# Two transformer blocks with memory attention, gated convolution, feed-forward and expert layers

A Trainium2 kernel in raw Bass, and a series of changes to it. Each change is traced through the code, then its result is given.

Most weights stream through one numbered sequence of tiles. SP loads each tile into one of two `raw` slots, ACT copies it into a rounded `w_hi` slot, DVE subtracts to form `w_lo`, and PE multiplies with three matmuls per block into one of two `psT` slots. `OWN` names the engine, ACT or DVE, that evacuates each tile; PE's `begin` waits on `lo_done` and on the `emptied` counts of the tile two places back. Norms and attention stand between the tile phases, a 31-tap convolution on DVE runs inside the gates phase, and the feed-forward and expert phases are grouped loops; many of these share `pool` chunks. Order between the engines comes from explicit semaphore counts, with `Tile` and `Tally` working out the values inside hardware loops.

## The inputs

The reference program's inputs, by name, type and shape:

~~~text
x: float32 [1, 256, 2048]
mem: float32 [1, 256, 2048]
mix_norm_g: float32 [1, 2048]
mem_norm_g: float32 [1, 2048]
w_in: float32 [1, 2048, 12288]
gate_b: float32 [1, 6144]
conv_w: float32 [1, 31, 1024]
conv_b: float32 [1, 1024]
conv_ln_g: float32 [1, 1024]
conv_ln_b: float32 [1, 1024]
w_conv_out: float32 [1, 1024, 2048]
rel_bias: float32 [1, 16, 513]
w_attn_out: float32 [1, 1024, 2048]
w_mem_kv: float32 [1, 2048, 2048]
w_mem_out: float32 [1, 1024, 2048]
w_o: float32 [1, 2048, 2048]
ffn_norm_g: float32 [1, 2048]
w_up: float32 [1, 2048, 11264]
ffn_conv_w: float32 [1, 3, 11264]
ffn_conv_b: float32 [1, 11264]
w_down: float32 [1, 5632, 2048]
final_norm_g: float32 [2048]
c_2: float32 [1, 2048]
rel_bias_2: float32 [32, 32]
router_w_2: float32 [2048, 16]
router_bias_2: float32 [16]
norm1_g_2: float32 [1, 2048]
norm2_g_2: float32 [1, 2048]
ada_w_2: float32 [1, 2048, 12288]
ada_b_2: float32 [1, 12288]
w_in_2: float32 [1, 2048, 5144]
nsa_pe_k_2: float32 [1, 32, 64]
nsa_pe_v_2: float32 [1, 32, 64]
nsa_cmp_w1_k_2: float32 [1, 2048, 128]
nsa_cmp_w2_k_2: float32 [1, 128, 64]
nsa_cmp_w1_v_2: float32 [1, 2048, 128]
nsa_cmp_w2_v_2: float32 [1, 128, 64]
sinks_2: float32 [1, 8]
mix_norm_g_2: float32 [1, 4, 512]
w_out_2: float32 [1, 2048, 2048]
exp_w_gate_2: float32 [1, 16, 2048, 512]
exp_w_up_2: float32 [1, 16, 2048, 512]
exp_w_down_2: float32 [1, 16, 512, 2048]
final_g_2: float32 [2048]
~~~

## The kernel

This version passes the check below. Parts that the changes do not touch are left out, as marked.

~~~python
from contextlib import ExitStack, contextmanager
import numpy as np
import concourse.bass as bass
from concourse import mybir
F32 = mybir.dt.float32
F32R = mybir.dt.float32r
U32 = mybir.dt.uint32
ALU = mybir.AluOpType
ACT = mybir.ActivationFunctionType
AX = mybir.AxisListType
P = 128
S = 256
D = 2048
DC = D // P
HALF = D // 2
HC = HALF // P
TAPS = 31
PAD = TAPS - 1
DFF = 5632
FC = DFF // P
G1 = FC // 4
NE = 16
EPS = 1e-6
NEG = -1e30
NCMP = (S - 32) // 16 + 1
RAW = 2
SPL = 4
AHEAD = SPL - 1
POOLC = 75
PHASES = [("km", HC, "A"), ("vm", HC, "A"), ("qm", HC, "A"), ("q", HC, "A"), ("k", HC, "A"),
# ... lines 31 to 34 left out
def owners():
    own = ""
    for _, n, who in PHASES:
        if who:
            own += who * n
        else:
            own += "A" * 8 + "AAAADDDDAAAA" * (n // 12 - 1) + "DDDD"
    return own
OWN = owners()
NT = len(OWN)
BASE = {}
_at = 0
for _name, _n, _ in PHASES:
    BASE[_name] = _at
    _at += _n
PARAMS = [("mem_norm_g", 16), ("mix_norm_g", 16), ("ffn_norm_g", 16), ("final_norm_g", 16),
          ("norm1_g", 16), ("norm2_g", 16), ("mix2_g", 16), ("final2_g", 16), ("gate_b", 48),
          ("conv_b", 8), ("ln_g", 8), ("ln_b", 8), ("ada_b", 96), ("c", 16),
          ("fconv_w", 3 * 88), ("fconv_b", 88), ("conv_w", TAPS * 8)]
PCOL = {}
_at = 0
for _name, _n in PARAMS:
    PCOL[_name] = (_at, _n)
    _at += _n
NPAR = _at
class Tile:
    def __init__(self, k, i=None, n=0, body=None):
        self.k, self.i, self.n, self.body = k, i, n, k if body is None else body
    def __add__(self, m):
        return Tile(self.k + m, self.i, self.n, self.body)
    def plus(self, value, slope):
        return value if self.i is None else value + slope * self.i
    def count(self):
        return self.plus(self.k + 1, self.n)
    def emptied(self, who):
        if self.i is None:
            return OWN[:max(self.k + 1, 0)].count(who)
        each = OWN[self.body:self.body + self.n].count(who)
        return OWN[:self.k + 1 + self.n].count(who) - each + each * self.i
class Tally:
    def __init__(self, sem):
        self.sem, self.n, self.i, self.per = sem, 0, None, 0
    def value(self):
        return self.n if self.i is None else self.n + self.per * self.i
    def add(self, ins):
        ins.then_inc(self.sem, 1)
        self.n += 1
        return self.value()
    @contextmanager
    def loop(self, i, per, rounds):
        self.i, self.per, began = i, per, self.n
        yield
        assert self.n - began == per, (self.n - began, per)
        self.i, self.n = None, began + per * rounds
def wait(eng, sem, value):
    if not isinstance(value, int) or value > 0:
        eng.wait_ge(sem, value)
KV_ORDER = [0, 4, 1, 5, 2, 6, 3, 7]
MEM_UNITS = [dict(kind="mem", q=2 * h, k=2 * h, v=2 * h) for h in range(4)]
LOCAL_UNITS = [dict(kind="local", q=h // 2, half=h % 2, k=h // 2, v=h // 2, head=h) for h in range(16)]
# ... lines 95 to 110 left out
SECOND_UNITS = second_units()
ALL_UNITS = MEM_UNITS + LOCAL_UNITS + SECOND_UNITS
def bias_dmas(unit):
    return {"mem": 0, "cmp": 0, "local": 4}.get(unit["kind"], 2)
def bias_total(u):
    return sum(bias_dmas(x) for x in ALL_UNITS[u % 2:u + 1:2])
NORMS = [("mem", 16), ("x", 16), ("lnmean", 8), ("lnvar", 8), ("ffn", 16), ("final", 16),
         ("norm1", 16), ("mixa", 4), ("mixb", 4), ("mixc", 4), ("mixd", 4), ("norm2", 16), ("final2", 16)]
NORM_AT = {n: k for k, (n, _) in enumerate(NORMS)}
# ... lines 120 to 127 left out
SPLITS = [("mem", 16), ("x", 16), ("oa", 8), ("om", 8), ("cv", 8), ("merged", 16), ("ffn", 16),
# ... lines 129 to 133 left out
def split_end(name):
    return sum(SPLIT_AT[name])
ADA_STEPS = {2: 1, 3: 2, 4: 3, 5: 4, 8: 5, 9: 6, 10: 7, 11: 8}
def build(nc, tiles, ada_tiles, x_d, mem_d, params_d, rel_rev, onehot_d, maskrow_d, ident_d,
          cmpmask_d, tab_d, sinks_d, rbias_d, router_d, gd_d, w1_d, w2_d, pe_d, grp_d, out, fbias_d, comb_d):
    with ExitStack() as ctx:
        def sb(name, shape, dt=F32):
            return ctx.enter_context(nc.sbuf_tensor(name, shape, dt))
        def ps(name, shape):
            return ctx.enter_context(nc.psum_tensor(name, shape, F32))
        def sem(name):
            return ctx.enter_context(nc.semaphore(name))
# ... lines 146 to 172 left out
        L = {n: sem(f"loaded_{n}") for n in
# ... lines 174 to 185 left out
        W = {n: sem(n) for n in names}
        bias_landed = [sem(f"bias_landed{i}") for i in range(2)]
        ada_landed = [sem(f"ada_landed{i}") for i in range(2)]
        def pc(name, j=None, n=1):
            at, width = PCOL[name]
            if j is None:
                return par[:, at:at + width]
            return par[:, at + j:at + j + n] if isinstance(j, int) else par[:, bass.ds(j + at, n)]
        def chunks(a, n):
            return pool[:, a:a + n, :]
        def flat(a, n):
            return pool[:, a:a + n, :].rearrange("p c s -> p (c s)")
        X, MEMX, KM, VM = 0, 16, 32, 40
        QM, Q, CV = 48, 56, 64
        K, V = 16, 24
        SQ = 64
        SQLN = 48
        GLU = 44
        B0, B1, B2 = 0, 16, 32
        H = 32
        ADA, ADACC = 0, 16
        US, YS, HF = 20, 25, 48
        PRE = 0
        Q2, K2, V2, W1, KP = 0, 16, 48, 64, 30
        SC1, SC2 = 0, 60
        Y, COMB, ES = 0, 16, 52
        GDRAW, RRAW = 60, 60
# ... lines 213 to 215 left out
        def one(name, src, c):
            return cv[:, c, :] if name in ("cv", "lnvar") else pool[:, src + c, :]
        us = flat(US, 5)[:, 0:4 * (S + 2)].rearrange("p (c s) -> p c s", c=4)
        _cols = [0]
        def col(n):
            _cols[0] += n
            return small[:, _cols[0] - n:_cols[0]]
# ... lines 223 to 235 left out
        def gate_col(part, qt, j):
            return gd[:, 24 * qt + j:24 * qt + j + 1]
        block = ctx.enter_context(nc.Block())
        @block.sync
        def _(sp):
            def load_tile(t):
                wait(sp, lo_done, (t + -RAW).count())
                sp.dma_start(raw[:, t.k % RAW, :], tiles[t.k if t.i is None else t.i * t.n + t.k])\
                    .then_inc(landed[t.k % RAW], 16)
# ... lines 245 to 249 left out
            for g in range(4):
                sp.wait_ge(W["final_ready"], 4 * g + 4)
                sp.dma_start(out[:, 4 * g:4 * g + 4, :], chunks(H + 4 * g, 4)).then_inc(W["output_stored"], 16)
            sp.wait_ge(W["output_stored"], 64)
        @block.scalar
        def _(act):
            def split(t):
                if t.i is None and t.k >= NT:
                    return
                wait(act, used, (t + -SPL).count())
                act.wait_ge(landed[t.k % RAW], t.plus(16 * (t.k // RAW + 1), 16 * (t.n // RAW)))
                nc.scalar.activation(w_hi[:, t.k % SPL, :], raw[:, t.k % RAW, :], ACT.Copy).then_inc(hi_done, 1)
            def sums(t, n=S):
                act.wait_ge(used, t.count())
                return psT[:, t.k % 2, 0:n]
            def linear(name, n, dest, scale, first=0):
                with act.Fori(0, n // 4) as i:
                    for k in range(4):
                        t = Tile(BASE[name] + first + k, i, 4)
                        split(t + AHEAD)
                        nc.scalar.activation(pool[:, bass.ds(i * 4 + (dest + k), 1), :], sums(t), ACT.Copy,
                                             scale=scale).then_inc(emptied["A"], 1)
            def others(name, n):
                with act.Fori(0, n // 4) as i:
                    for k in range(4):
                        split(Tile(BASE[name] + k, i, 4) + AHEAD)
            def norm(name, src, sq=SQ):
                n = dict(NORMS)[name]
                for g in range(n // 4):
                    at = SQ_AT[name] + g
                    wait(act, W["sums_part"], at - 1)
                    nc.scalar.activation(chunks(sq + 4 * (at % 2), 4), (cv[:, 4 * g:4 * g + 4, :] if name == "lnvar" else chunks(src + 4 * g, 4)),
                                         ACT.Square).then_inc(W["squares_ready"], 1)
                act.wait_ge(W["variance_ready"], NORM_AT[name] + 1)
                nc.scalar.activation(var[:, :], var[:, :], ACT.Sqrt).then_inc(W["std_ready"], 1)
            def hi(name, src, dst, bias=None, pre=None):
                for c in range(SPLIT_AT[name][1]):
                    if pre:
                        act.wait_ge(W["normed_ready"], PRE_AT[pre] + c + 1)
                    nc.scalar.activation(a_hi[:, dst + c, :], one(name, src, c), ACT.Identity,
                                         bias=zero if bias is None else bias[:, c:c + 1])\
                        .then_inc(W["act_hi_ready"], 1)
            def attend(units, at, scratch):
                n = len(units)
                for u in range(n + 2):
# ... lines 295 to 309 left out
                    if u >= 2:
                        v = u - 2
                        unit, slot = units[v], (at + v) % 2
                        act.wait_ge(W["probs_transposed"], at + v + 1)
                        wait(act, W["pv_ready"], at + v - 1)
                        dst = flat(scratch + 4 + 2 * slot, 2)
                        if unit["kind"] == "cmp":
# ... lines 317 to 343 left out
            with act.Fori(0, HC // 2) as i:
                for k in range(4):
                    t = Tile(BASE["glu"] + k, i, 4)
                    split(t + AHEAD)
                    if k % 2 == 0:
                        act.wait_ge(W["conv_in"], 2 * i + (k // 2 + 1))
                    nc.scalar.activation(pool[:, GLU + k, :], sums(t), ACT.Copy if k % 2 else ACT.Sigmoid)\
                        .then_inc(emptied["A"], 1)
            act.wait_ge(W["head_out"], 20)
            act.wait_ge(W["conv_in"], 2 + HC)
            with act.Fori(0, 4) as i:
                for k in range(12):
                    t = Tile(BASE["gates"] + k, i, 12)
                    split(t + AHEAD)
                    nc.scalar.activation(pool[:, bass.ds(12 * i + k, 1), :], sums(t), ACT.Sigmoid,
                                         bias=pc("gate_b", 12 * i + k)).then_inc(emptied["A"], 1)
            hi("oa", Q, 8)
            hi("om", QM, 0)
# ... lines 362 to 376 left out
            others("wo", DC)
            act.wait_ge(emptied["D"], OWN[:BASE["ffn"]].count("D"))
            norm("ffn", H)
            act.wait_ge(used, BASE["ffn"])
            hi("ffn", PRE, 0, pre="ffn")
            def ffn_up(t, g, half, row):
                for k in range(4):
# ... lines 384 to 389 left out
                    nc.scalar.activation(pool[:, YS + k, :], src, ACT.Identity, scale=row("fconv_w", 2 * 88 + f),
                                         bias=row("fconv_b", f)).then_inc(emptied["A"], 1)
                    if k % 2:
                        act.wait_ge(W["taps_done"], 8 * g + (4 * half + k + 1))
                        nc.scalar.activation(pool[:, YS + k, :], pool[:, YS + k, :], ACT.Silu)\
                            .then_inc(W["silu_done"], 1)
            def expert_up(t, g, half, row):
                for k in range(4):
                    split(t + k + AHEAD)
                    if k % 2 == 0:
                        act.wait_ge(W["pairs_read"], 4 * g + (4 * G1 + 2 * half + k // 2 + 1))
                    nc.scalar.activation(pool[:, ES + k, :], sums(t + k), ACT.Copy if k % 2 else ACT.Silu)\
                        .then_inc(emptied["A"], 1)
            def hidden_hi(t, g, before):
                act.wait_ge(W["pairs_read"], 4 * g + (4 * before + 6))
                act.wait_ge(used, t.count())
                nc.scalar.activation(h_hi[:, :, :], chunks(HF, 4), ACT.Copy).then_inc(W["hidden_hi"], 1)
            def groups(name, up, n, before):
                b = BASE[name]
                for half in range(2):
                    up(Tile(b + 4 * half), 0, half, pc)
                hidden_hi(Tile(b + 7), 0, before)
                with act.Fori(0, n - 1) as i:
                    t = Tile(b + 8, i, 12)
                    up(t, i + 1, 0, pc)
                    for k in range(4):
                        split(t + 4 + k + AHEAD)
                    up(t + 8, i + 1, 1, pc)
                    hidden_hi(t + 11, i + 1, before)
                for k in range(4):
                    split(Tile(b + 12 * n - 4 + k) + AHEAD)
            act.wait_ge(L["par"], 16)
            nc.scalar.activation(cact[:, :], pc("c"), ACT.Silu).then_inc(W["c_act"], 1)
            groups("ffn", ffn_up, G1, 0)
            act.wait_ge(emptied["D"], OWN[:BASE["q2"]].count("D"))
            norm("final", H)
            act.wait_ge(W["normed_ready"], PRE_AT["norm1"])
# ... lines 427 to 433 left out
            hflat = h_hi[:, :, :].rearrange("p c s -> p (c s)")
            nc.scalar.activation(hflat[:, 0:384], flat(GDRAW, 2)[:, 0:384], ACT.Copy).then_inc(W["gd_hi"], 1)
            for k in range(4):
                t = Tile(BASE["mixed2"] + k)
                split(t + AHEAD)
                nc.scalar.activation(pool[:, V2 + 8 + k, :], sums(t), ACT.Copy).then_inc(emptied["A"], 1)
            act.wait_ge(W["gd_sums"], 1)
            nc.scalar.activation(gd, psO[:, 0:48], ACT.Sigmoid).then_inc(W["gd_ready"], 1)
# ... lines 442 to 451 left out
            others("wout", DC)
            act.wait_ge(emptied["D"], OWN[:BASE["moe"]].count("D"))
            norm("norm2", H)
            act.wait_ge(used, BASE["moe"])
            hi("norm2", PRE, 0, bias=mod[:, 48:64], pre="norm2")
            act.wait_ge(L["router"], 16)
            nc.scalar.activation(hflat[:, 0:256], flat(RRAW, 1)[:, 0:256], ACT.Copy).then_inc(W["router_hi"], 1)
            act.wait_ge(W["router_sums"], 1)
            nc.scalar.activation(aff, psO[:, 0:32], ACT.Sigmoid).then_inc(W["affinity"], 1)
            act.wait_ge(W["combine_tr"], 1)
            nc.scalar.activation(pool[0:NE, RRAW + 2, :], psP[0:NE, 0:S], ACT.Copy).then_inc(W["combine_copied"], 1)
            groups("moe", expert_up, NE, G1)
            act.wait_ge(W["first_out"], DC)
            norm("final2", H)
        @block.tensor
        def _(pe):
            def begin(t):
                pe.wait_ge(lo_done, t.count())
                for who in "AD":
                    wait(pe, emptied[who], (t + -2).emptied(who))
            def three(ps_out, w, x_hi, x_lo, k, first, last):
                slot = w.k % SPL
                wh, wl = w_hi[:, slot, k * P:k * P + P], w_lo[:, slot, k * P:k * P + P]
                nc.tensor.matmul(ps_out, wh, x_hi, start=first, stop=False)
                nc.tensor.matmul(ps_out, wh, x_lo, start=False, stop=False)
                return nc.tensor.matmul(ps_out, wl, x_hi, start=False, stop=last)
            def feature_major(t):
                begin(t)
                for k in range(DC):
                    last = three(psT[:, t.k % 2, 0:S], t, a_hi[:, k, :], a_lo[:, k, :], k, k == 0, k == DC - 1)
                last.then_inc(used, 1)
            def token_major(t):
                begin(t)
                slot = t.k % SPL
                for tt in range(2):
                    dst = psT[:, t.k % 2, tt * P:tt * P + P]
                    for k in range(DC):
                        xh, xl = a_hi[:, k, tt * P:tt * P + P], a_lo[:, k, tt * P:tt * P + P]
                        wh, wl = w_hi[:, slot, k * P:k * P + P], w_lo[:, slot, k * P:k * P + P]
                        nc.tensor.matmul(dst, xh, wh, start=k == 0, stop=False)
                        nc.tensor.matmul(dst, xh, wl, start=False, stop=False)
                        last = nc.tensor.matmul(dst, xl, wh, start=False, stop=k == DC - 1)
                last.then_inc(used, 1)
            def half_width(t, a):
                begin(t)
                for n in range(2):
                    for k in range(HC):
                        last = three(psT[:, t.k % 2, n * S:n * S + S], t, a_hi[:, a + k, :], a_lo[:, a + k, :],
                                     HC * n + k, k == 0, k == HC - 1)
                last.then_inc(used, 1)
            def down(t):
                begin(t)
                for n in range(4):
                    for k in range(4):
                        last = three(psT[:, t.k % 2, n * S:n * S + S], t, h_hi[:, k, :], h_lo[:, k, :],
                                     4 * n + k, k == 0, k == 3)
                last.then_inc(used, 1)
            def tiles_of(name, n, multiply, *args):
                peeled = 4 if name in ("km", "ya") else 0
                for k in range(peeled):
                    multiply(Tile(BASE[name] + k), *args)
                with pe.Fori(0, (n - peeled) // 4) as i:
                    for k in range(4):
                        multiply(Tile(BASE[name] + peeled + k, i, 4), *args)
            def norm(name, sq=SQ):
                n = dict(NORMS)[name]
                wait(pe, W["variance_ready"], NORM_AT[name])
                for g in range(n // 4):
                    at = SQ_AT[name] + g
                    pe.wait_ge(W["squares_ready"], at + 1)
                    for c in range(4):
                        last = nc.tensor.matmul(psN, ones[:, :], pool[:, sq + 4 * (at % 2) + c, :],
                                                start=g == 0 and c == 0, stop=g == n // 4 - 1 and c == 3)
                    last.then_inc(W["sums_part"], 1)
            def outs_before(units, u):
                return sum(x.get("part") in (None, 2) for x in units[:u])
            def attend(units, at, scratch, q0, k0, v0, outs):
                n = len(units)
                for u in range(n + 3):
                    if u < n:
                        unit, slot = units[u], (at + u) % 2
                        wait(pe, W["exp_ready"], at + u - 1)
                        for qt in range(2):
                            dst = psS[:, slot, qt * S:qt * S + S]
# ... lines 536 to 549 left out
                    if 2 <= u < n + 2:
                        v = u - 2
                        unit, slot = units[v], (at + v) % 2
                        pe.wait_ge(W["probs_ready"], at + v + 1)
                        wait(pe, W["probs_copied"], at + v)
                        for qt in range(2):
                            p = pool[:, scratch + 2 * slot + qt, :]
# ... lines 557 to 565 left out
                    if u >= 3:
# ... lines 567 to 570 left out
                        if part in (None, 0):
                            wait(pe, W["head_out"], outs + outs_before(units, v))
                        pT = flat(scratch + 4 + 2 * slot, 2)
                        if unit["kind"] == "mem":
# ... lines 575 to 595 left out
            pe.wait_ge(L["ident"], 16)
            pe.wait_ge(emptied["A"], BASE["q"])
            pe.wait_ge(W["variance_ready"], 2)
            attend(MEM_UNITS, 0, SC1, QM, KM, VM, 0)
            tiles_of("q", HC, feature_major)
            tiles_of("k", HC, feature_major)
            tiles_of("v", HC, token_major)
            pe.wait_ge(emptied["A"], BASE["glu"])
            attend(LOCAL_UNITS, 4, SC1, Q, K, V, 4)
            tiles_of("glu", 2 * HC, feature_major)
            tiles_of("gates", 3 * DC, feature_major)
            pe.wait_ge(W["conv_done"], HC)
            pe.wait_ge(W["head_out"], 20)
            for c in range(HC):
                last = nc.tensor.matmul(psN, ones[:, :], cv[:, c, :], start=c == 0, stop=c == HC - 1)
            last.then_inc(W["mean_sums"], 1)
            norm("lnvar", SQLN)
            pe.wait_ge(W["act_lo_ready"], split_end("oa"))
            tiles_of("ya", HC, half_width, 8)
            pe.wait_ge(W["act_lo_ready"], split_end("om"))
            tiles_of("ym", HC, half_width, 0)
            pe.wait_ge(W["act_lo_ready"], split_end("cv"))
            tiles_of("yc", HC, half_width, 8)
            pe.wait_ge(W["act_lo_ready"], split_end("merged"))
            tiles_of("wo", DC, feature_major)
            norm("ffn")
            pe.wait_ge(W["act_lo_ready"], split_end("ffn"))
            def ada_reduce(g):
                pe.wait_ge(W["ada_used"], 8 * g + 8)
                wait(pe, W["ada_copied"], g)
                for m in range(8):
                    last = nc.tensor.matmul(psP[:, m:m + 1], flat(ADACC, 4)[:, m * P:m * P + P], ones[:, 0:1],
                                            start=True, stop=True)
                last.then_inc(W["ada_sums"], 1)
            def groups(name, n, before, ada):
                b = BASE[name]
                for k in range(8):
                    feature_major(Tile(b + k))
                with pe.Fori(0, n - 1) as i:
                    t = Tile(b + 8, i, 12)
                    for k in range(4):
                        feature_major(t + k)
                        if ada and k == 0:
                            ada_reduce(i)
                    pe.wait_ge(W["hidden_lo"], i + (before + 1))
                    for k in range(4):
                        down(t + 4 + k)
                    for k in range(4):
                        feature_major(t + 8 + k)
                if ada:
                    ada_reduce(n - 1)
                pe.wait_ge(W["hidden_lo"], before + n)
                for k in range(4):
                    down(Tile(b + 12 * n - 4 + k))
                if ada:
                    ada_reduce(n)
            groups("ffn", G1, 0, True)
            pe.wait_ge(L["tables"], 48)
            pe.wait_ge(W["ada_copied"], G1 + 1)
            nc.tensor.matmul(psP[0:32, :], flat(Q2, 1)[0:32, 0:32], flat(Q2 + 1, 2)[0:32, :], start=True, stop=True)\
                .then_inc(W["bias_rows"], 1)
# ... lines 657 to 668 left out
            def narrow(n):
                for tt in range(2):
                    for k in range(DC):
                        xh, xl = a_hi[:, k, tt * P:tt * P + P], a_lo[:, k, tt * P:tt * P + P]
                        dst = psO[:, tt * n:tt * n + n]
                        nc.tensor.matmul(dst, xh, hh[:, k * n:k * n + n], start=k == 0, stop=False)
                        nc.tensor.matmul(dst, xh, hl[:, k * n:k * n + n], start=False, stop=False)
                        last = nc.tensor.matmul(dst, xl, hh[:, k * n:k * n + n], start=False, stop=k == DC - 1)
                return last
            pe.wait_ge(W["variance_ready"], NORM_AT["norm1"] + 1)
            narrow(24).then_inc(W["gd_sums"], 1)
            for r in range(2):
                pe.wait_ge(W["cmp_in"], r + 1)
                wait(pe, W["cmp_sums"], r)
                for part in range(2):
                    pe.wait_ge(L["w1"], 32 * (2 * r + part + 1))
# ... lines 685 to 702 left out
            pe.wait_ge(W["cmp_ready"], 2)
            pe.wait_ge(emptied["A"], OWN[:BASE["wout"]].count("A"))
            attend(SECOND_UNITS, 20, SC2, Q2, K2, V2, 20)
            for m in range(4):
# ... lines 707 to 724 left out
        def _(dve):
            step = Tally(W["dve_step"])
            def link(ins):
                dve.wait_ge(step.sem, step.add(ins))
            def lo(t):
                if t.i is None and t.k >= NT:
                    return
                dve.wait_ge(hi_done, t.count())
                nc.vector.tensor_tensor(w_lo[:, t.k % SPL, :], raw[:, t.k % RAW, :],
                                        w_hi[:, t.k % SPL, :].bitcast(F32), ALU.subtract).then_inc(lo_done, 1)
            def others(name, n):
                with dve.Fori(0, n // 4) as i:
                    for k in range(4):
                        lo(Tile(BASE[name] + k, i, 4) + AHEAD)
            def root(name, width):
                m = NORM_AT[name]
                dve.wait_ge(W["sums_part"], SQ_AT[name] + dict(NORMS)[name] // 4)
                nc.vector.tensor_scalar(var[:, :], psN, 1.0 / width, EPS, ALU.mult, ALU.add)\
                    .then_inc(W["variance_ready"], 1)
                dve.wait_ge(W["std_ready"], m + (1 if m < NORM_AT["lnmean"] else 0))
                link(nc.vector.reciprocal(rstd[:, :], var[:, :]))
            def normed(name, src, dst, gain):
                for c in range(dict(NORMS)[name]):
                    nc.vector.scalar_tensor_tensor(one(name, dst, c), one(name, src, c), gain[:, c:c + 1],
                                                   rstd[:, :], ALU.mult, ALU.mult).then_inc(W["normed_ready"], 1)
            def act_lo(name, src, dst, bias=None):
                for c in range(SPLIT_AT[name][1]):
                    dve.wait_ge(W["act_hi_ready"], SPLIT_AT[name][0] + c + 1)
                    nc.vector.scalar_tensor_tensor(a_lo[:, dst + c, :], one(name, src, c),
                                                   zero if bias is None else bias[:, c:c + 1],
                                                   a_hi[:, dst + c, :].bitcast(F32), ALU.add, ALU.subtract)\
                        .then_inc(W["act_lo_ready"], 1)
            def attend(units, at, scratch, q0):
                n = len(units)
                for u in range(n + 3):
                    if u < n:
                        unit, slot = units[u], (at + u) % 2
                        dve.wait_ge(W["scores_ready"], at + u + 1)
                        wait(dve, W["probs_transposed"], at + u - 1)
                        if bias_dmas(unit):
                            dve.wait_ge(bias_landed[slot], 16 * bias_total(at + u))
# ... lines 766 to 807 left out
                        ins.then_inc(W["recip_ready"], 1)
                    if u >= 3:
                        v = u - 3
                        unit = units[v]
                        if unit.get("part") in (None, 2):
                            dve.wait_ge(W["pv_ready"], at + v + 1)
                            if unit["kind"] == "mem":
                                ins = nc.vector.tensor_copy(chunks(q0 + unit["q"], 2).rearrange("p c s -> p (c s)"),
                                                            psO[:, :])
                            else:
                                r = 64 * unit["half"]
                                ins = nc.vector.tensor_copy(pool[r:r + 64, q0 + unit["q"], :], psO[r:r + 64, 0:S])
                            ins.then_inc(W["head_out"], 1)
            nc.vector.memset(ones[:, :], 1.0).then_inc(W["ones_set"], 1)
            nc.vector.memset(zero, 0.0).then_inc(W["ones_set"], 1)
            nc.vector.memset(w8, -3.0e38).then_inc(W["ones_set"], 1)
            dve.wait_ge(W["ones_set"], 3)
            dve.wait_ge(L["par"], 16)
            root("mem", D)
            normed("mem", MEMX, MEMX, pc("mem_norm_g"))
            for k in range(AHEAD):
                lo(Tile(k))
            act_lo("mem", MEMX, 0)
            others("km", HC)
            others("vm", HC)
            root("x", D)
            normed("x", X, X, pc("mix_norm_g"))
            act_lo("x", X, 0)
            others("qm", HC)
            attend(MEM_UNITS, 0, SC1, QM)
            others("q", HC)
            others("k", HC)
            others("v", HC)
            attend(LOCAL_UNITS, 4, SC1, Q)
            nc.vector.memset(hp[:, :, 0:PAD], 0.0).then_inc(W["conv_in"], 2)
            with dve.Fori(0, HC // 2) as i:
                for k in range(4):
                    t = Tile(BASE["glu"] + k, i, 4)
                    lo(t + AHEAD)
                    if k % 2:
                        dve.wait_ge(emptied["A"], t.emptied("A"))
                        nc.vector.tensor_tensor(hp[:, bass.ds(2 * i + k // 2, 1), PAD:PAD + S], pool[:, GLU + k - 1, :],
                                                pool[:, GLU + k, :], ALU.mult).then_inc(W["conv_in"], 1)
            dve.wait_ge(W["conv_in"], 2 + HC)
            taps = [(j, tap) for j in range(2) for tap in range(TAPS)]
            with dve.Fori(0, 4) as i:
                with step.loop(i, 2 * TAPS - 2, 4):
                    for k in range(12):
                        lo(Tile(BASE["gates"] + k, i, 12) + AHEAD)
                        for j, tap in taps[len(taps) * k // 12:len(taps) * (k + 1) // 12]:
                            c = 2 * i + j
                            dst = cv[:, bass.ds(c, 1), :]
                            src = hp[:, bass.ds(c, 1), tap:tap + S]
                            w = pc("conv_w", 8 * tap + c)
                            if tap == 0:
                                dve.wait_ge(W["conv_done"], c)
                                link(nc.vector.tensor_scalar(dst, src, w, pc("conv_b", c), ALU.mult, ALU.add))
                                continue
                            ins = nc.vector.scalar_tensor_tensor(dst, src, w, dst, ALU.mult, ALU.add)
                            if tap == TAPS - 1:
                                ins.then_inc(W["conv_done"], 1)
                            else:
                                link(ins)
            act_lo("oa", Q, 8)
            act_lo("om", QM, 0)
            dve.wait_ge(W["mean_sums"], 1)
            nc.vector.tensor_scalar(rstd[:, :], psN, 1.0 / HALF, None, ALU.mult).then_inc(W["variance_ready"], 1)
            dve.wait_ge(W["variance_ready"], NORM_AT["lnmean"] + 1)
            for c in range(HC):
                ins = nc.vector.tensor_tensor(cv[:, c, :], cv[:, c, :], rstd[:, :], ALU.subtract)
            ins.then_inc(W["centered"], 1)
            dve.wait_ge(W["centered"], 1)
            root("lnvar", HALF)
            normed("lnvar", CV, CV, pc("ln_g"))
            def gated(name, gates, into):
                with dve.Fori(0, HC // 4) as i:
                    for k in range(4):
                        t = Tile(BASE[name] + k, i, 4)
                        lo(t + AHEAD)
                        dve.wait_ge(used, t.count())
                        g = pool[:, bass.ds(8 * i + (gates + 2 * k), 2), :].rearrange("p c s -> p (c s)")
                        nc.vector.tensor_tensor(g, psT[:, t.k % 2, 0:2 * S], g, ALU.mult).then_inc(emptied["D"], 1)
                        if into is not None:
                            m = pool[:, bass.ds(8 * i + (into + 2 * k), 2), :].rearrange("p c s -> p (c s)")
                            dve.wait_ge(emptied["D"], t.emptied("D"))
                            nc.vector.tensor_tensor(m, m, g, ALU.add).then_inc(W["merged_ready"], 1)
            gated("ya", B1, None)
            dve.wait_ge(emptied["D"], HC)
            act_lo("cv", CV, 8)
            gated("ym", B2, B1)
# ... lines 898 to 902 left out
            with dve.Fori(0, DC // 4) as i:
                for k in range(4):
                    t = Tile(BASE["wo"] + k, i, 4)
                    lo(t + AHEAD)
                    dve.wait_ge(used, t.count())
                    h = pool[:, bass.ds(4 * i + (H + k), 1), :]
                    nc.vector.tensor_tensor(h, psT[:, t.k % 2, 0:S], h, ALU.add).then_inc(emptied["D"], 1)
            dve.wait_ge(emptied["D"], OWN[:BASE["ffn"]].count("D"))
            root("ffn", D)
            normed("ffn", H, PRE, pc("ffn_norm_g"))
# ... lines 913 to 927 left out
            def ada_copy(g):
                dve.wait_ge(W["ada_sums"], g + 1)
                dst = mod[:, 8 * g:8 * g + 8] if isinstance(g, int) else mod[:, bass.ds(8 * g, 8)]
                nc.vector.tensor_copy(dst, psP[:, 0:8]).then_inc(W["ada_copied"], 1)
            def ffn_up(t, k, g, half):
                f = 8 * g + (4 * half + k)
                dve.wait_ge(emptied["A"], (t + k).emptied("A"))
                y = pool[:, YS + k, :]
                link(nc.vector.scalar_tensor_tensor(y, us[:, k, 1:1 + S], pc("fconv_w", 88 + f), y, ALU.mult, ALU.add))
                nc.vector.scalar_tensor_tensor(y, us[:, k, 0:S], pc("fconv_w", f), y, ALU.mult, ALU.add)\
                    .then_inc(W["taps_done"], 1)
                if k % 2:
                    dve.wait_ge(W["silu_done"], 4 * g + (2 * half + k // 2 + 1))
                    nc.vector.tensor_tensor(pool[:, HF + 2 * half + k // 2, :], y, pool[:, YS + k - 1, :], ALU.mult)\
                        .then_inc(W["pairs_read"], 1)
            def expert_up(t, k, g, half):
                if k % 2:
                    dve.wait_ge(emptied["A"], (t + k).emptied("A"))
                    h = pool[:, HF + 2 * half + k // 2, :]
                    w = pool[:, COMB + g, :] if isinstance(g, int) else pool[:, bass.ds(g + COMB, 1), :]
                    link(nc.vector.tensor_tensor(h, pool[:, ES + k - 1, :], pool[:, ES + k, :], ALU.mult))
                    nc.vector.tensor_tensor(h, h, w, ALU.mult).then_inc(W["pairs_read"], 1)
            def add_down(t, k, acc):
                dve.wait_ge(used, (t + k).count())
                a = flat(acc + 4 * k, 4)
                nc.vector.tensor_tensor(a, psT[:, (t + k).k % 2, :], a, ALU.add).then_inc(emptied["D"], 1)
            def hidden_lo(g):
                dve.wait_ge(W["hidden_hi"], g + 1)
                nc.vector.tensor_tensor(h_lo[:, :, :], chunks(HF, 4), h_hi[:, :, :].bitcast(F32), ALU.subtract)\
                    .then_inc(W["hidden_lo"], 1)
                dve.wait_ge(W["hidden_lo"], g + 1)
            def groups(name, up, n, before, acc, ada, links):
                b = BASE[name]
                for k in range(8):
                    lo(Tile(b + k) + AHEAD)
                    up(Tile(b + 4 * (k // 4)), k % 4, 0, k // 4)
                    if ada:
                        ada_tile(k, 0)
                hidden_lo(before)
                with dve.Fori(0, n - 1) as i:
                    with step.loop(i, links, n - 1):
                        t = Tile(b + 8, i, 12)
                        for k in range(12):
                            lo(t + k + AHEAD)
                            if 4 <= k < 8:
                                add_down(t + 4, k - 4, acc)
                            else:
                                up(t + 4 * (k // 4), k % 4, i + 1, k // 8)
                            if ada and k == 1:
                                ada_copy(i)
                            if ada and k in ADA_STEPS:
                                ada_tile(ADA_STEPS[k] - 1, i + 1)
                        hidden_lo(i + (before + 1))
                if ada:
                    ada_copy(n - 1)
                for k in range(4):
                    lo(Tile(b + 12 * n - 4 + k) + AHEAD)
                    add_down(Tile(b + 12 * n - 4), k, acc)
                    if ada:
                        for j in (2 * k, 2 * k + 1):
                            ada_tile(j, n)
                if ada:
                    ada_copy(n)
            dve.wait_ge(W["c_act"], 1)
            groups("ffn", ffn_up, G1, 0, H, True, 8 + 8)
            dve.wait_ge(W["ada_copied"], G1 + 1)
            link(nc.vector.tensor_tensor(mod[:, :], mod[:, :], pc("ada_b"), ALU.add))
            nc.vector.scalar_tensor_tensor(scale1[:, :], mod[:, 16:32], 1.0, pc("norm1_g"), ALU.add, ALU.mult)
            link(nc.vector.scalar_tensor_tensor(scale2[:, :], mod[:, 64:80], 1.0, pc("norm2_g"), ALU.add, ALU.mult))
            dve.wait_ge(W["bias_rows"], 1)
            nc.vector.tensor_tensor(flat(Q2 + 5, 2)[0:32, :], psP[0:32, :], flat(Q2 + 3, 2)[0:32, :], ALU.add)\
                .then_inc(W["bias_rows_copied"], 1)
            dve.wait_ge(emptied["D"], OWN[:BASE["q2"]].count("D"))
            root("final", D)
            normed("final", H, H, pc("final_norm_g"))
# ... lines 1003 to 1016 left out
            dve.wait_ge(L["cmp"], 80)
            dve.wait_ge(emptied["A"], OWN[:BASE["mixed2"] + 1].count("A"))
            for r in range(2):
                wait(dve, W["cmp_hidden"], 2 * r)
                src = pool[:, V2 + 8 if r else K2 + 9, :].rearrange("p (m b) -> p b m", b=16)
                pe_r = flat(29, 1)[:, 32 * r:32 * r + 32]
# ... lines 1023 to 1056 left out
            with dve.Fori(0, DC // 4) as i:
                for k in range(4):
                    t = Tile(BASE["wout"] + k, i, 4)
                    lo(t + AHEAD)
                    dve.wait_ge(used, t.count())
                    h = pool[:, bass.ds(4 * i + (H + k), 1), :]
                    nc.vector.scalar_tensor_tensor(h, psT[:, t.k % 2, 0:S], mod[:, bass.ds(4 * i + (32 + k), 1)], h,
                                                   ALU.mult, ALU.add).then_inc(emptied["D"], 1)
            dve.wait_ge(emptied["D"], OWN[:BASE["moe"]].count("D"))
            root("norm2", D)
            normed("norm2", H, PRE, scale2)
# ... lines 1068 to 1105 left out
            groups("moe", expert_up, NE, G1, Y, False, 4)
            dve.wait_ge(emptied["D"], OWN.count("D"))
            for c in range(DC):
                nc.vector.scalar_tensor_tensor(pool[:, H + c, :], pool[:, Y + c, :], mod[:, 80 + c:81 + c],
# ... lines 1110 to 1117 left out
            def toeplitz(dst, dram, base, rows, cols):
                pl.dma_start(dst, bass.AP(dram.tensor, base, [[dram.shape[2] - 1, rows], [1, cols]]))\
                    .then_inc(bias_landed[slot_[0]], 16)
# ... lines 1121 to 1205 left out
SMALL_LOADS = 6
INPUTS = ["tiles", "ada_tiles", "x", "mem", "params", "rel_rev", "onehot", "maskrow", "ident", "cmpmask",
          "tab", "sinks", "rbias", "router", "gd", "w1", "w2", "pe", "grp"]
def bucket(dist):
    dist = np.maximum(dist, 0)
    large = 16 + (np.log(np.maximum(dist, 1).astype(np.float32) / np.float32(16))
                  / np.float32(np.log(2048 / 16)) * np.float32(16)).astype(np.int32)
    return np.where(dist < 16, dist, np.minimum(large, 31))
def constants():
# ... lines 1215 to 1224 left out
    grp = np.tile(np.concatenate([np.arange(NE) // 4, np.arange(NE)]), (P, 1))
    return dict(onehot=onehot, maskrow=maskrow, ident=np.eye(P, dtype=np.float32),
                cmpmask=cmpmask.astype(np.float32), grp=grp.astype(np.float32))
def layout(a):
    def chunk_cols(v):
        return v.reshape(-1, P).T
    def fm(x):
        return np.ascontiguousarray(x.T.reshape(-1, P, x.shape[0]).transpose(1, 0, 2))
    def cut(w, kc, nc_):
        k, n = w.shape
        t = w.reshape(k // (kc * P), kc, P, n // (nc_ * P), nc_, P)
        return t.transpose(3, 0, 2, 4, 1, 5).reshape(-1, P, 2048)
    def down(w):
        k, n = w.shape
        t = w.reshape(k // 512, 4, P, n // 512, 4, P)
        return t.transpose(0, 3, 2, 4, 1, 5).reshape(-1, P, 2048)
    def pairs(a_, b_):
        return np.stack([a_, b_], axis=1).reshape(-1, P, 2048)
    def grouped(up, dn):
        n = len(dn) // 4
        up, dn = up.reshape(n, 8, P, 2048), dn.reshape(n, 4, P, 2048)
        parts = [up[0]]
        for g in range(1, n):
            parts += [up[g, 0:4], dn[g - 1], up[g, 4:8]]
        return parts + [dn[n - 1]]
# ... lines 1250 to 1258 left out
    def heads(w):
        return w.reshape(D, 8, 64)[:, KV_ORDER].reshape(D, 512)
    def rows(w):
        w = w.reshape(4, 8, 64, -1).copy()
        for m in (1, 3):
            w[m] = w[m][KV_ORDER]
        return w.reshape(D, -1)
# ... lines 1266 to 1288 left out
    out["rel_rev"] = np.tile(a["rel_bias"][0][:, None, ::-1], (1, 64, 1))
# ... lines 1290 to 1294 left out
    def w1(w):
        return w[0].reshape(2, 16, 64, P).transpose(0, 2, 1, 3).reshape(2, 64, 2048)
# ... lines 1297 to 1301 left out
def kernel(**inputs):
# ... lines 1303 to 1307 left out
    for name in INPUTS:
        arrays[name + "_dram"] = np.ascontiguousarray(laid[name])
        args.append(nc.dram_tensor(name + "_dram", laid[name].shape, F32, kind="ExternalInput").ap())
    out = nc.dram_tensor("out_dram", (P, DC, S), F32, kind="ExternalOutput").ap()
    fbias = nc.dram_tensor("bias_rows_dram", (32, P, 512), F32, kind="Internal").ap()
    comb = nc.dram_tensor("combine_dram", (NE, S), F32, kind="Internal").ap()
# ... lines 1314 to 1318 left out
~~~

## The check

Each version is built for the chip and then run in the instruction-level simulator with its race detector on. The run must end, and the outputs must be finite and agree with the reference within bounds. A version can fail by a data race (a PSUM bank conflict among them), a semaphore race, a deadlock, NaN or inf, wrong values, a read of memory that it has not written, or a refusal by the build. The simulator fills memory that was never written with NaN and refuses most reads of bytes that still belong to an earlier tile.

## Change 1, to the kernel above

~~~diff
--- before.py
+++ after.py
@@ -622,7 +622,6 @@
             pe.wait_ge(W["act_lo_ready"], split_end("ffn"))
             def ada_reduce(g):
                 pe.wait_ge(W["ada_used"], 8 * g + 8)
-                wait(pe, W["ada_copied"], g)
                 for m in range(8):
                     last = nc.tensor.matmul(psP[:, m:m + 1], flat(ADACC, 4)[:, m * P:m * P + P], ones[:, 0:1],
                                             start=True, stop=True)
@@ -860,12 +859,15 @@
                             src = hp[:, bass.ds(c, 1), tap:tap + S]
                             w = pc("conv_w", 8 * tap + c)
                             if tap == 0:
-                                dve.wait_ge(W["conv_done"], c)
+                                if j:
+                                    dve.wait_ge(W["conv_done"], c)
                                 link(nc.vector.tensor_scalar(dst, src, w, pc("conv_b", c), ALU.mult, ALU.add))
                                 continue
                             ins = nc.vector.scalar_tensor_tensor(dst, src, w, dst, ALU.mult, ALU.add)
                             if tap == TAPS - 1:
                                 ins.then_inc(W["conv_done"], 1)
+                                if j:
+                                    dve.wait_ge(W["conv_done"], c + 1)
                             else:
                                 link(ins)
             act_lo("oa", Q, 8)
~~~

The change drops PE's `ada_copied` wait from `ada_reduce`, and in the convolution loop keeps the `conv_done` wait before tap 0 only for the odd channel while adding one after that channel's last tap. Two things are to be checked: whether each `ada_copy` has read `psP` before the next `ada_reduce` writes it, and whether every `conv_done` wait asks for a count already issued.

In the loop of `groups`, DVE runs `ada_copy(i)` at `k == 1` of trip i. PE calls `ada_reduce(i)` just after `feature_major(t)`, whose `begin` waits on `lo_done` for tile b + 8 + 12i. `ada_reduce(0)` has no copy before it; for later trips, with `AHEAD` 3, DVE issues that tile's `lo` at k = 9 of trip i − 1, behind `ada_copy(i - 1)`. The Trainium skill's page "PSUM — Partial Sum Buffer" says VectorE's queue is strict FIFO, so the copy has read `psP`. After the loop, `ada_reduce(10)` stands behind tile b + 127, whose `lo` comes at k = 8 of trip 9, after `ada_copy(9)`. `ada_reduce(11)` stands behind tile b + 131, whose `lo` follows `ada_copy(10)`.

In the convolution, trip i handles channels 2i and 2i + 1, and each last tap adds 1 to `conv_done`. Tap 0 of the odd channel waits for 2i + 1, supplied by the even channel's last tap. The new wait asks for 2i + 2, supplied by the odd tap just issued. That also covers the next even channel, whose old wait asked for exactly 2(i + 1). The last trip ends at 8, which is `HC`.

Verdict: it passes the check.

Result: the version passed the check.

## Change 2, to the kernel above

~~~diff
--- before.py
+++ after.py
@@ -622,7 +622,6 @@
             pe.wait_ge(W["act_lo_ready"], split_end("ffn"))
             def ada_reduce(g):
                 pe.wait_ge(W["ada_used"], 8 * g + 8)
-                wait(pe, W["ada_copied"], g)
                 for m in range(8):
                     last = nc.tensor.matmul(psP[:, m:m + 1], flat(ADACC, 4)[:, m * P:m * P + P], ones[:, 0:1],
                                             start=True, stop=True)
~~~

The change deletes PE's wait on `ada_copied` at the start of `ada_reduce`, leaving only its wait on `ada_used`. Two things are to be checked: whether reaching `8 * g + 8` on `ada_used` implies that the preceding `ada_copy` has finished reading `psP`, and whether that holds for the calls after the loop, `ada_reduce(n - 1)` and `ada_reduce(n)`, as well as inside it.

DVE runs `ada_copy(i)` at `k == 1` of trip i and calls `ada_tile` for group i + 1 only at the keys of `ADA_STEPS`, 2 to 5 and 8 to 11, so those calls all stand behind that copy. A second printed order closes the case without the body of `ada_tile`. PE calls `ada_reduce(i)` after `feature_major(t)` on tile b + 8 + 12i, whose `begin` waits on `lo_done`. DVE issues that tile's `lo` three tiles ahead, at k = 9 of trip i − 1, eight steps after `ada_copy(i - 1)`. VectorE's queue is strict FIFO, so that signal puts the read of `psP` in the past. `ada_reduce(0)` has no copy before it.

`G1` is 11, so the loop runs trips 0 to 9. `ada_reduce(10)` follows tile b + 127, whose `lo` is issued at k = 8 of trip 9, behind `ada_copy(9)`. DVE then runs `ada_copy(10)` and only after it the `lo` of tile b + 131. PE needs that `lo` for its fourth `down`, which precedes `ada_reduce(11)`. Every write of `psP` in `ada_reduce` is ordered after the copy before it.

Verdict: it passes the check.

Result: the version passed the check.

## Change 3, to the kernel above

~~~diff
--- before.py
+++ after.py
@@ -820,6 +820,7 @@
                             ins.then_inc(W["head_out"], 1)
             nc.vector.memset(ones[:, :], 1.0).then_inc(W["ones_set"], 1)
             nc.vector.memset(zero, 0.0).then_inc(W["ones_set"], 1)
+            nc.vector.memset(hp[:, :, 0:PAD], 0.0).then_inc(W["conv_in"], 2)
             nc.vector.memset(w8, -3.0e38).then_inc(W["ones_set"], 1)
             dve.wait_ge(W["ones_set"], 3)
             dve.wait_ge(L["par"], 16)
~~~

The change adds a second clearing of the `hp` padding near the start of the DVE stream, which also adds 2 to `conv_in`. Two things are to be checked: whether ACT still overwrites each `GLU` chunk only after the product that reads it, and whether every product in `hp` is complete before the taps that read it, given the waits for `2 + HC`.

Pairs of `GLU` chunks alternate between 44–45 and 46–47, so ACT's write for pair p must follow product p − 2. Pairs 0 and 1 land on `VM` chunks, which PE reads in attention; `sums(t)` waits on a PE tile issued behind that. `conv_in` now holds 4 before the first product, so ACT's wait for `2 * i + (k // 2 + 1)`, which is p + 1, no longer shows that. ACT first runs `split(t + AHEAD)`, though, and at glu tile 2p that waits for tile 2p + 3 to land. SP starts this load only once `lo_done` counts tile 2p + 1. DVE issues that `lo` at step 2p − 2, after product p − 2 at step 2p − 3, and VectorE's queue is strict FIFO.

The increments now total 2 + 2 + 8 = 12, so a wait for 10 covers both clearings and products 0 to 5, hence channels 0 to 5. Channels 6 and 7 are first read in trip 3 of the gates loop, after 180 `link` waits on DVE instructions queued behind all eight products. ACT rewrites chunks 44–47 in that same trip, at gates tiles whose `lo` DVE issued inside the gates loop, also behind the products.

Verdict: it passes the check.

Result: the version passed the check.
